# A change to a kernel

A Trainium2 kernel in raw Bass. Each change is traced through the code before it is run; then its result is given, and at the end why.

## The inputs

From the reference program:

~~~python
D_MODEL = 1024
BATCH = 1
SEQ = 256
DEPTH = 1
GRID_W = 64
HEAD_DIM = 64
NA_HEADS = 8
NA_WIN_H = 8
NA_WIN_W = 16
GQA_HEADS = 8
GQA_KV_HEADS = 2
Q_BLOCK = 128
ROPE_THETA = 10000.0
PEER_HEADS = 8
PEER_NKEYS = 128
PEER_EXPERTS = PEER_NKEYS * PEER_NKEYS
PEER_QDIM = 256
PEER_HALF = PEER_QDIM // 2
PEER_TOPK = 16
PEER_CHUNK = 128
EPS = 1e-6
NA_WIDTH = NA_HEADS * HEAD_DIM
GQA_Q_WIDTH = GQA_HEADS * HEAD_DIM
GQA_KV_WIDTH = GQA_KV_HEADS * HEAD_DIM
IN_SPLITS = (NA_WIDTH, NA_WIDTH, NA_WIDTH, GQA_Q_WIDTH, GQA_KV_WIDTH, GQA_KV_WIDTH, D_MODEL, D_MODEL)
IN_WIDTH = sum(IN_SPLITS)
IN_SPLIT_POINTS = tuple(int(p) for p in np.cumsum(IN_SPLITS)[:-1])
GDN_HEADS = 4
GDN_DK = 128
GDN_DV = 128
HG_HEADS = 4
HG_DK = 128
HG_DV = 128
GDN_QK = GDN_HEADS * GDN_DK
GDN_V = GDN_HEADS * GDN_DV
HG_K = HG_HEADS * HG_DK
HG_V = HG_HEADS * HG_DV
D_MIX = GDN_V + HG_V
D_IN = 2 * GDN_QK + 2 * GDN_V + 2 * GDN_HEADS + 2 * HG_K + 2 * HG_V
CONV_K = 4
CHUNK = 64
N_EXPERTS = 64
def setup_inputs(seed=0):
    out = dict(first_inputs(seed))
    for name, value in second_inputs(seed + 1).items():
        if name != "x":
            out[name + "_2"] = value
    return out
def setup_inputs(seed=0):
    import zlib
    import numpy as np
    out = dict(_drawn_inputs(seed))
    spreads = {}
    factors = {'norm1_w_2': 3.744,
     'gdn_norm_w_2': 34.458,
     'hg_lb_2': 8.0,
     'hg_norm_w_2': 28.356,
     'final_norm_w_2': 8.798,
     'norm2_w_2': 8.0,
     'router_bias_2': 7.302}
    for name, (base, spread) in spreads.items():
        noise = np.random.default_rng([zlib.crc32(name.encode()), seed]).standard_normal(out[name].shape)
        drawn = base * np.exp(spread * noise) if base else spread * noise
        out[name] = jnp.asarray(drawn.astype(out[name].dtype))
    for name, factor in factors.items():
        out[name] = (out[name] * factor).astype(out[name].dtype)
    return out
~~~

## The kernel

This version passes the check below. Parts that the changes do not touch are left out, as marked.

~~~python
from contextlib import ExitStack
import numpy as np
import concourse.bass as bass
from concourse import mybir
F32 = mybir.dt.float32
U32 = mybir.dt.uint32
ALU = mybir.AluOpType
ACT = mybir.ActivationFunctionType
AX = mybir.AxisListType.X
P = 128
SLOT = 2048
NS = 8
NEG = -1e30
# ... lines 14 to 20 stand in the diff
        ("rb", 64), ("fin", 1024)]
def offsets(spec):
    at, out = 0, {}
    for name, n in spec:
        out[name] = (at, n)
        at += n
    return out, at
CO, CN = offsets(CONSTS)
VO, VN = offsets(VECS)
RO, RN = offsets(ROWS)
class Lane:
    def __init__(self, sem, strict):
        self.sem, self.strict, self.n, self.items, self.seen = sem, strict, 0, [], {}
    def wait(self, *toks):
        for sem, value in toks:
            if self.seen.get(id(sem), 0) < value:
                self.items.append((sem, value, None))
                self.seen[id(sem)] = value
    def last(self):
        return (self.sem, self.n)
    def do(self, fn, *toks):
        if self.strict and self.n:
            self.wait(self.last())
        self.wait(*toks)
        self.n += 1
        self.items.append((self.sem, 1, fn))
        return (self.sem, self.n)
    def free(self, fn, *toks):
        self.wait(*toks)
        self.n += 1
        self.items.append((self.sem, 1, fn))
        return (self.sem, self.n)
    def quiet(self, fn, *toks):
        self.wait(*toks)
        self.items.append((None, 0, fn))
# ... lines 56 to 64 stand in the diff
            else:
                fn(eng).then_inc(sem, value)
class Banks:
    def __init__(self, ps, which, readers):
        self.ps, self.which, self.readers, self.at = ps, which, readers, 0
    def take(self, lane):
        b = self.which[self.at % len(self.which)]
        self.at += 1
        lane.wait(*self.readers.get(b, []))
        self.readers[b] = []
        return b, self.ps[:, b, :]
class Stream:
    def __init__(self, ring, sems):
        self.ring, self.sems, self.units = ring, sems, []
    def next(self, src):
        n = len(self.units)
        cols = src.shape[-1]
        slot = n % NS
        self.units.append([src, cols, None])
# ... lines 84 to 91 stand in the diff
            lane.dma(self.ring[:, slot * SLOT:slot * SLOT + cols], src, self.sems[slot])
class Arena:
    def __init__(self, t, size):
        self.t, self.size, self.at, self.top = t, size, 0, 0
    def __call__(self, *shape, parts=P):
        n = int(np.prod(shape))
        v = self.t[0:parts, self.at:self.at + n]
        self.at += n
        self.top = max(self.top, self.at)
        assert self.at <= self.size, (self.at, self.size)
        if len(shape) == 2:
            v = v.rearrange("p (a b) -> p a b", b=shape[1])
        elif len(shape) == 3:
            v = v.rearrange("p (a b c) -> p a b c", b=shape[1], c=shape[2])
        elif len(shape) == 4:
            v = v.rearrange("p (a b c d) -> p a b c d", b=shape[1], c=shape[2], d=shape[3])
        return v
def program(nc, I, out, dbg):
    ctx = ExitStack()
    with ctx:
        def sem(name):
            return ctx.enter_context(nc.semaphore(name))
        SIZE = 53200
# ... lines 115 to 120 stand in the diff
        A = Lane(sem("s_scalar"), True)
        G = Lane(sem("s_pool"), True)
# ... lines 123 to 129 stand in the diff
        HT = mem(8, 256)
        MOD = mem(6144)
        CST = mem(CN)
        VEC = mem(VN)
        SM = mem(256)
        base = mem.at
        def const(name):
            a, n = CO[name]
            return CST[:, a:a + n]
        def vec(name):
            a, n = VO[name]
            return VEC[:, a:a + n]
        ident, ones = const("ident"), const("ones")
        eps = const("eps")
        def row_load(name, dst, s, *toks):
            a, n = RO[name]
            A.dma(dst, I["rows"][0:1, a:a + n].to_broadcast([P, n]), s, *toks)
        A.dma(X, I["x"].rearrange("(t p) d -> p t d", p=P), s_x)
        A.dma(CST, I["consts"], s_const)
        A.dma(VEC, I["vecs"], s_vec)
        t_const, t_vec, t_x = (s_const, 16), (s_vec, 16), (s_x, 16)
        readers = {}
        rot = Banks(ps, list(range(8)), readers)
        def mm(o, lhsT, rhs, start, stop, *toks, inc=False):
            def fn(e):
                return e.matmul(o, lhsT, rhs, start=start, stop=stop)
            return T.free(fn, *toks) if inc else T.quiet(fn, *toks)
        def tr(o, in_, *toks, inc=False, n=P):
# ... lines 158 to 175 stand in the diff
            return A.do(lambda e: e.activation(o, a, f, bias=bias, scale=scale, accum_out=accum), *toks)
        def recip(o, a, *toks):
            return V.do(lambda e: e.reciprocal(o, a), *toks)
        def rsum(o, a, *toks):
            return V.do(lambda e: e.tensor_reduce(o, a, AX, ALU.add), *toks)
        def rmax(o, a, *toks):
            return V.do(lambda e: e.tensor_reduce(o, a, AX, ALU.max), *toks)
        def fence():
            toks = [x.last() for x in (T, V, A, G) if x.n]
            for x in (T, V, A, G):
                x.wait(*toks)
        def bc(a, shape):
            return a.to_broadcast(shape)
# ... lines 189 to 192 left out
        def turn(dst, src, evac, *toks):
            last = None
            for t in range(2):
                for q in range(2):
                    b, pb = rot.take(T)
                    for j in range(4):
                        c = 4 * q + j
                        tok = tr(pb[:, j * 128:(j + 1) * 128], src[:, t, c * 128:(c + 1) * 128], *toks, inc=j == 3)
                    last = evac(dst[:, 4 * q:4 * q + 4, t * 128:(t + 1) * 128],
                                pb.rearrange("p (j n) -> p j n", j=4), 4 * q, tok)
                    readers[b] = [last]
            return last
        def dump(name, ap_, *toks):
            if name in dbg:
# ... lines 207 to 209 left out
                for x in (T, V, A, G):
                    x.wait((s_dbg, 16 * dbg["n"]))
        mem.at = base
        SC = SM[:, 0:2]
        XN = mem(2, 1024)
        JK = mem(1024)
        T.wait(t_const)
        V.wait(t_const)
        A.wait(t_const)
# ... lines 219 to 222 left out
        def evac_n1(o, i, c, tok, g=n1):
            return tt(o, i, bc(g[:, c:c + 4].unsqueeze(2), [P, 4, 128]), ALU.mult, tok, t_vec)
        t_h = turn(HT, XN, evac_n1, tok)
        mem.at = base
        for x in (V, A, G, T):
            x.wait(T.last(), V.last(), A.last())
# ... lines 229 to 259 left out
        T.wait(t_h)
# ... lines 261 to 296 left out
        for t in range(2):
# ... lines 298 to 306 left out
            sin = const("sin")[:, t * 64:(t + 1) * 64].rearrange("p (a b c) -> p a b c", a=2, b=2)
            q4 = q.rearrange("p h (a b c) -> p h a b c", a=2, b=2)
            r4 = R1.rearrange("p h (a b c) -> p h a b c", a=2, b=2)
# ... lines 310 to 318 left out
            b2, pb2 = rot.take(T)
            for j in range(4):
                tr(pb[:, j * 128:(j + 1) * 128], R2[:, 2 * j:2 * j + 2, :].rearrange("p h d -> p (h d)"), tok)
            for j in range(2):
                t2 = tr(pb2[:, j * 128:(j + 1) * 128],
# ... lines 324 to 331 left out
        mem.at = mark2
# ... lines 333 to 344 left out
        def scores(i):
            kind, t, h = work[i]
            b, pb = rot6.take(T)
            lo = 64 * (h % 2)
# ... lines 349 to 356 left out
            if kind == 0:
                prev = [info[i - 2]["exp"]] if i >= 2 else []
# ... lines 359 to 362 left out
                src = s
            else:
                rmax(m, pb[:, 0:256], tok)
                src = pb[:, 0:256]
            tk = ts(m, m, -1.0, None, ALU.mult, None)
            prev = [info[i - 3]["tr"]] if i >= 3 else []
# ... lines 369 to 372 left out
        def turns(i):
# ... lines 374 to 377 left out
            prev = [info[i - 3]["pv"]] if i >= 3 else []
# ... lines 379 to 382 left out
        def values(i):
            kind, t, h = work[i]
# ... lines 385 to 392 left out
            if h == 7:
# ... lines 394 to 398 left out
                b, p2 = rot6.take(T)
# ... lines 400 to 403 left out
                V.wait(tok)
# ... lines 405 to 414 left out
        TM = mem(2, 512)
        for j in range(2):
            na, ua, ta = st.next(I["w_pa"][j])
            nb, ub, tb = st.next(I["w_pb"][j])
            for m in range(4):
# ... lines 420 to 426 left out
                t1 = TM[:, c % 2, :]
# ... lines 428 to 432 left out
        for j in range(4):
# ... lines 434 to 437 left out
            T.wait(t_mg)
# ... lines 439 to 441 left out
        mem.at = base
# ... lines 443 to 449 left out
        mem.at = base
        XN = mem(2, 1024)
        JK = mem(1024)
# ... lines 453 to 455 left out
        t_h = turn(HT, XN, lambda o, i, c, tok: evac_n1(o, i, c, tok, g=vec("n2")), tok)
        fence()
        mem.at = base
        SCR = mem(2, 16, 128)
# ... lines 460 to 472 left out
        s_sk = sem("s_sk")
        mem.at = mem_peer
# ... lines 475 to 477 left out
        for j in range(8):
            n, u, tok = st.next(I["w_q"][j])
            def cb(p, t, j=j):
                prev = [tq[j - 2]] if j >= 2 else []
# ... lines 482 to 493 left out
            V.wait(tk)
            for t_ in range(2):
                for p_ in range(2):
                    hp = 2 * j + p_
                    s, s2 = SCR[:, t_, hp, :], S2[:, 0:128]
# ... lines 499 to 501 left out
        iota = const("iota")
# ... lines 503 to 534 left out
        mem.at = mem_peer
# ... lines 536 to 540 left out
        T.wait(*[x for b in range(4) for x in readers.get(b, [])])
        g_pe, b_free, a_free = {}, {}, {}
        def build(half):
            for g in range(32):
                bo, ao = BO[:, g % 2, :, :], AO[:, g % 2, :, :]
                V.wait(*[b_free[k] for k in ((half, g - 2),) if k in b_free])
                if g < 2 and half:
                    V.wait(g_pe["last"])
# ... lines 549 to 564 left out
        acc = [ps[:, b, :] for b in range(4)]
        hid_last = []
        units = {}
# ... lines 568 to 622 left out
        mem.at = base
        SH1, SC1, G1, SH2, SC2, G2 = [MOD[:, i * 1024:(i + 1) * 1024] for i in range(6)]
        s_rw2 = sem("s_rw2")
        XN = mem(2, 1024)
        JK = mem(1024)
# ... lines 628 to 630 left out
        V.wait((s_rw2, 32))
# ... lines 632 to 641 left out
        def evac_plain(o, i, c, tok):
            return copy(o, i, tok)
        t_h = turn(HT, XN, evac_plain, tok)
        fence()
        mem.at = base
        GA = mem(2, 512)
        GB = mem(2, 512)
        IB = mem(2, 512)
        QB = mem(4, 256)
        KB = mem(4, 256)
        LF = mem(4, 256)
        QKV = mem(12, 256)
# ... lines 654 to 663 left out
        tk = tt(LBT[:, 4:8], lb[:, 4:8], LM, ALU.subtract)
        tk = act(LBT, LBT, ACT.Exp, tk)
# ... lines 666 to 671 left out
        for j in range(16):
            n, u, tok = st.next(I["w_in2"][j])
            if j < 6:
# ... lines 675 to 678 left out
                for c in (2 * j, 2 * j + 1):
# ... lines 680 to 684 left out
                    V.wait(A.last())
# ... lines 686 to 690 left out
            elif j < 10:
                def cb(p, t, j=j):
# ... lines 693 to 698 left out
                    A.wait(k)
# ... lines 700 to 711 left out
        b, pb = rot.take(T)
# ... lines 713 to 717 left out
        mem.at = mark3
# ... lines 719 to 724 left out
        tk = act(x1, pb[0:4, 256:512], ACT.Identity, bias=dt)
        readers[b] = [tk]
        act(TMP[0:4, 1, :], x1, ACT.Abs)
        act(TMP[0:4, 1, :], TMP[0:4, 1, :], ACT.Exp, scale=-1.0)
        tk = act(TMP[0:4, 1, :], TMP[0:4, 1, :], ACT.Ln, bias=const("one")[0:4, :])
# ... lines 730 to 745 left out
        tk = V.last()
        for w, (src, dst) in enumerate(((beta, BROW), (gl, GROW))):
# ... lines 748 to 755 left out
        b, pb = rot.take(T)
        for w, src in enumerate((beta, gl)):
# ... lines 758 to 761 left out
        readers[b] = [r]
        SQ = mem(8, 256)
        qk = QKV[:, 0:8, :]
        tk = act(SQ, qk, ACT.Square)
# ... lines 766 to 772 left out
        tk = ts(QKV[:, 0:4, :], QKV[:, 0:4, :], float(128) ** -0.5, None, ALU.mult, None)
        QN, KN = QKV[:, 0:4, :], QKV[:, 4:8, :]
        fence()
        mem.at = mark3 + 256 * 5 + 256 * 8
        KBT = mem(4, 256)
        tk = tt(KBT, KN, BROW, ALU.mult)
        EG = mem(4, 128)
        KPT = mem(4, 128)
        QDT = mem(4, 128)
# ... lines 782 to 784 left out
        VT = mem(2, 512)
        KTOK = mem(512)
        for q in range(3):
            b, pb = rot.take(T)
            for h in range(4):
                src = QKV[:, 8 + h, q * 128:(q + 1) * 128] if q < 2 else KN[:, h, 0:128]
# ... lines 791 to 797 left out
        tk = tt(TL, GROW[:, :, 127:128].rearrange("p a b -> p (a b)"), COL[:, 1, 0, :], ALU.subtract)
        tk = act(TL, TL, ACT.Exp, tk)
# ... lines 800 to 803 left out
        AT = mem(2, 4, 128)
        TT_ = mem(2, 4, 128)
        RT = mem(2, 4, 128)
        XX = mem(2, 4, 128)
        LMK = BROW.rearrange("p h n -> p (h n)").rearrange("p (t h n) -> p t h n", t=2, h=4)
        OA = QKV[:, 8:12, :].rearrange("p c n -> p (c n)").rearrange("p (t n) -> p t n", t=2)
        SS = TMP[:, 0:2, :].rearrange("p a n -> p (a n)")
# ... lines 811 to 826 left out
        for k in range(7):
            for t in range(2):
# ... lines 829 to 831 left out
                for h in range(4):
                    t1 = mm(pb[:, h * 128:(h + 1) * 128], LMK[:, t, h, :], TT_[:, t, h, :], True, True, tk, inc=h == 3)
# ... lines 834 to 836 left out
                b2, pb2 = rot.take(T)
                for h in range(4):
                    mm(pb[:, h * 128:(h + 1) * 128], RT[:, t, h, :], XX[:, t, h, :], True, True, r)
                    t1 = mm(pb2[:, h * 128:(h + 1) * 128], XX[:, t, h, :], RT[:, t, h, :], True, True, inc=h == 3)
# ... lines 841 to 844 left out
        VNEW = XX
        for t in range(2):
            s = slice(t * 128, (t + 1) * 128)
            if t:
                b, pb = rot.take(T)
                for h in range(4):
                    t1 = mm(pb[:, h * 128:(h + 1) * 128], KPT[:, h, :], SS[:, h * 128:(h + 1) * 128], True, True,
# ... lines 852 to 855 left out
            for h in range(4):
                t1 = mm(pb[:, h * 128:(h + 1) * 128], RT[:, t, h, :], VT[:, t, h * 128:(h + 1) * 128], True, True,
# ... lines 858 to 861 left out
            for h in range(4):
                o = pb[:, h * 128:(h + 1) * 128]
                t1 = mm(o, AT[:, t, h, :], VNEW[:, t, h, :], True, t == 0, r, inc=(t == 0 and h == 3))
                if t:
                    t1 = mm(o, QDT[:, h, :], SS[:, h * 128:(h + 1) * 128], False, True, inc=h == 3)
            r2 = copy(OA[:, t, :], pb, t1)
            readers[b] = [r2]
            if t == 0:
                b, pb = rot.take(T)
                for h in range(4):
                    t1 = mm(pb[:, h * 128:(h + 1) * 128], KTOK[:, h * 128:(h + 1) * 128], VNEW[:, 0, h, :], True, True,
# ... lines 873 to 877 left out
        mem.at = mark3 - 12 * 256
# ... lines 879 to 881 left out
        OA = OAK
        OB = mem(2, 512)
        AT = mem(2, 4, 128)
        D = mem(2, 4, 256)
        QE = mem(2, 4, 256)
        KE = mem(2, 4, 256)
        SS = mem(512)
        EB_ = mem(4, 256)
        KTOK = mem(512)
        for t in range(2):
            s = slice(t * 128, (t + 1) * 128)
            b, pb = rot.take(T)
            for h in range(4):
                t1 = mm(pb[:, h * 128:(h + 1) * 128], KB[:, h, s], QB[:, h, s], True, True, inc=h == 3)
# ... lines 896 to 900 left out
        for k in range(7):
            m = 1 << k
            nb = 1024 // (2 * m)
# ... lines 904 to 910 left out
            prev = [pe_lv[k - 2]] if k >= 2 else []
            t1 = tt(QE[:, k % 2, :, :], QB, Dk, ALU.mult, tk, *prev)
            t2 = tt(KE[:, k % 2, :, :], KB, Dk, ALU.mult, tk, *prev, L=G)
            V.wait(t2)
            for t in range(2):
                s = slice(t * 128, (t + 1) * 128)
                b, pb = rot.take(T)
                for h in range(4):
                    tk = mm(pb[:, h * 128:(h + 1) * 128], KE[:, k % 2, h, s], QE[:, k % 2, h, s], True, True,
                            t1, t2, inc=h == 3)
# ... lines 921 to 925 left out
        tk = act(EB_[:, :, 128:256], LF[:, :, 128:256], ACT.Exp, V.last())
        tk = tt(EB_[:, :, 128:256], EB_[:, :, 128:256], QB[:, :, 128:256], ALU.mult, tk)
        tk = tt(EB_[:, :, 0:128], bc(LF[:, :, 127:128], [P, 4, 128]), LF[:, :, 0:128], ALU.subtract)
        tk = act(EB_[:, :, 0:128], EB_[:, :, 0:128], ACT.Exp, tk)
        tk = tt(EB_[:, :, 0:128], EB_[:, :, 0:128], KB[:, :, 0:128], ALU.mult, tk)
        b, pb = rot.take(T)
        for h in range(4):
            t1 = tr(pb[:, h * 128:(h + 1) * 128], EB_[:, h, 0:128], tk, inc=h == 3)
        r = copy(KTOK, pb, t1)
        readers[b] = [r]
        b, pb = rot.take(T)
        for h in range(4):
            t1 = mm(pb[:, h * 128:(h + 1) * 128], KTOK[:, h * 128:(h + 1) * 128], IB[:, 0, h * 128:(h + 1) * 128],
                    True, True, r, inc=h == 3)
        t_ss = copy(SS, pb, t1)
        readers[b] = [t_ss]
        for t in range(2):
            b, pb = rot.take(T)
            for h in range(4):
                o = pb[:, h * 128:(h + 1) * 128]
                t1 = mm(o, AT[:, t, h, :], IB[:, t, h * 128:(h + 1) * 128], True, t == 0, t_ss,
                        inc=(t == 0 and h == 3))
                if t:
                    t1 = mm(o, EB_[:, h, 128:256], SS[:, h * 128:(h + 1) * 128], False, True, inc=h == 3)
            r2 = copy(OB[:, t, :], pb, t1)
# ... lines 951 to 953 left out
        mem.at = mark3 - 12 * 256 + 2048
        ON = mem(2, 1024)
        RWG = mem(640)
        JK = mem(512)
        s_rw3 = sem("s_rw3")
        row_load("gdn", RWG[:, 0:128], s_rw3)
        row_load("hg", RWG[:, 128:640], s_rw3)
        V.wait((s_rw3, 32))
        s4 = SM[:, 172:176]
        for t in range(2):
# ... lines 964 to 976 left out
            stt(ob, ob, s4[:, 0:1], RWG[:, 128:640], ALU.mult, ALU.mult)
            tok = tt(ON[:, t, 512:1024], ob, GB[:, t, :], ALU.mult)
        t_h = turn(HT, ON, evac_plain, tok)
        T.wait(t_h)
        MT = mem(2, 2, 256)
        for j in range(4):
            n, u, tok = st.next(I["w_out2"][j])
            def cb(p, t, j=j):
                c = slice(j * 256, (j + 1) * 256)
                m = MT[:, j % 2, :, :]
                r = tt(m, p, bc(G1[:, c].unsqueeze(1), [P, 2, 256]), ALU.mult, t)
                tt(X[:, :, c], X[:, :, c], m, ALU.add)
                return r
# ... lines 990 to 996 stand in the diff
        s_rw4 = sem("s_rw4")
        row_load("n2b", RWM[:, 0:1024], s_rw4)
        row_load("rb", RWM[:, 1024:1088], s_rw4)
        V.wait((s_rw4, 32))
        ts(JK, SC2, 1.0, None, ALU.add, None)
        tt(RWM[:, 0:1024], RWM[:, 0:1024], JK, ALU.mult)
# ... lines 1003 to 1010 stand in the diff
        SEL = mem(2, 64)
        GS = mem(8, 8)
        GV = mem(8)
        V8 = mem(8)
        I8 = mem(8).bitcast(U32)
        F8 = mem(8)
        OH = mem(8, 64)
        GM = mem(8)
# ... lines 1019 to 1024 stand in the diff
            for k in range(8):
                tk = mm(pb[:, 0:64], HT[:, k, t * 128:(t + 1) * 128], wr[:, k, :], k == 0, k == 7, inc=k == 7)
            sc, se = SCO[:, t, :], SEL[:, t, :]
            tk = act(sc, pb[:, 0:64], ACT.Sigmoid, tk)
            readers[b] = [tk]
            tt(se, sc, RWM[:, 1024:1088], ALU.add, tk)
            for g in range(8):
                V.free(lambda e, g=g, se=se: e.max(out=GS[:, g, :], in_=se[:, 8 * g:8 * g + 8]), V.last())
            tt(GV, GS[:, :, 0:1].rearrange("p a b -> p (a b)"), GS[:, :, 1:2].rearrange("p a b -> p (a b)"), ALU.add)
            V.do(lambda e: e.max(out=V8, in_=GV))
            V.do(lambda e: e.max_index(out=I8, in_max=V8, in_values=GV))
            copy(F8, I8)
            o4 = OH[:, 0:4, 0:8]
            tt(o4, bc(iota[:, 0:8].unsqueeze(1), [P, 4, 8]), bc(F8[:, 0:4].unsqueeze(2), [P, 4, 8]), ALU.is_equal)
            rsum(GM, o4.rearrange("p k e -> p e k"))
            ts(GM, GM, 1.0, -NEG, ALU.subtract, ALU.mult)
            e3 = EM.rearrange("p (g e) -> p g e", g=8)
            tt(e3, se.rearrange("p (g e) -> p g e", g=8), bc(GM.unsqueeze(2), [P, 8, 8]), ALU.add)
            V.do(lambda e: e.max(out=V8, in_=EM))
            V.do(lambda e: e.max_index(out=I8, in_max=V8, in_values=EM))
# ... lines 1045 to 1050 stand in the diff
            tk = ts(GT[:, t, :], EM, z1, 2.5, ALU.mult, ALU.mult)
            b, pb = rot.take(T)
# ... lines 1053 to 1141 stand in the diff
            S.emit(eng)
        @block.scalar
        def _(eng):
            A.emit(eng)
        @block.vector
        def _(eng):
            V.emit(eng)
        @block.tensor
        def _(eng):
            T.emit(eng)
        @block.gpsimd
        def _(eng):
            G.emit(eng)
def top16(V, s, s2, v0, v1, i0, i1):
    n = s.shape[-1]
    s2 = s2[:, 0:n]
# ... lines 1158 to 1162 left out
def constants():
    c = np.zeros((P, CN), np.float32)
    def put(name, v):
        a, n = CO[name]
        c[:v.shape[0], a:a + n] = v.reshape(v.shape[0], n)
# ... lines 1168 to 1175 left out
    put("level", np.stack(lv, 1))
    sel = np.zeros((4, 4, P))
    for h in range(4):
        sel[h, h] = 1
    put("sel", sel)
    inv = np.float32(10000.0) ** (-np.arange(16, dtype=np.float32) / np.float32(16))
    tok = np.arange(256)
    ar = (tok // 64).astype(np.float32)[:, None] * inv[None]
    ac = (tok % 64).astype(np.float32)[:, None] * inv[None]
    cos = np.concatenate([np.cos(ar), np.cos(ar), np.cos(ac), np.cos(ac)], 1)
    sin = np.concatenate([-np.sin(ar), np.sin(ar), -np.sin(ac), np.sin(ac)], 1)
    put("cos", cos.reshape(2, P, 64).transpose(1, 0, 2))
    put("sin", sin.reshape(2, P, 64).transpose(1, 0, 2))
# ... lines 1189 to 1194 stand in the diff
    return np.ascontiguousarray(w.reshape(K // P, P, N // n, n).transpose(2, 1, 0, 3)).reshape(N // n, P, K // P * n)
def chunks(v):
    return v.reshape(-1, P).T
def layout(x):
    d = {"x": x["x"][0], "consts": constants()}
    v = np.zeros((P, VN), np.float32)
    def put(name, a):
        o, n = VO[name]
        v[:a.shape[0], o:o + n] = a.reshape(a.shape[0], n)
    put("n1", chunks(x["norm1_g"][0]))
    put("n2", chunks(x["norm2_g"][0]))
    put("c", chunks(x["c_2"][0]))
# ... lines 1207 to 1224 left out
    d["na_bias"] = np.ascontiguousarray(bias.reshape(2, P, 8, 256).transpose(1, 0, 2, 3))
    d["w_in"] = columns(x["w_in"][0], 256)
    d["w_pa"] = columns(x["w_proj_a"][0], 512)
    d["w_pb"] = columns(x["w_proj_b"][0], 512)
    d["w_out"] = columns(x["w_out"][0], 256)
    d["w_q"] = columns(x["peer_w_q"][0], 256)
    d["subkeys"] = np.ascontiguousarray(x["peer_sub_keys"][0].transpose(3, 0, 1, 2)).reshape(P, 2048)
    u = x["peer_u"][0].reshape(P, P, 8, P).transpose(0, 3, 2, 1).reshape(P, P, 1024)
    d["peer"] = np.concatenate([u, x["peer_v"][0].reshape(P, P, 1024)], 2)
    d["b_ada"] = x["b_ada_2"]
    d["w_ada"] = np.ascontiguousarray(x["w_ada_2"][0].reshape(8, P, 3, 2048).transpose(0, 2, 1, 3))
# ... lines 1236 to 1246 stand in the diff
    import numpy as _np
    import concourse.bacc as _bacc
    from concourse import mybir as _mybir
    from concourse.bass_utils import run_bass_kernel_spmd as _run
    nc = _bacc.Bacc("TRN2", target_bir_lowering=False, num_devices=1)
    arrays, I = {}, {}
    for name, a in layout({k: _np.asarray(v) for k, v in inputs.items()}).items():
        a = _np.ascontiguousarray(a)
        arrays[f"in_{name}"] = a
        I[name] = nc.dram_tensor(f"in_{name}", a.shape, _mybir.dt.from_np(a.dtype), kind="ExternalInput").ap()
    out = nc.dram_tensor("out_0", (256, 1024), _mybir.dt.float32, kind="ExternalOutput").ap()
    program(nc, I, out, {})
    r = _run(nc, [arrays], core_ids=[0])
    return r.results[0]["out_0"].reshape(1, 256, 1024)
~~~

## The check

Each version is built for the chip and then run in the instruction-level simulator with its race detector on. The run must end, and the outputs must be finite and agree with the reference within bounds. A version can fail by a data race, a semaphore race, a deadlock, NaN or inf, wrong values, a read of memory that it has not written, or a refusal by the build. The simulator fills memory that was never written with NaN and refuses most reads of bytes that still belong to an earlier tile.

## Change 1, to the kernel above

~~~diff
--- before.py
+++ after.py
@@ -14,7 +14,7 @@
 LOW = -3e38
 EPS = 1e-6
 CONSTS = [("ident", 128), ("ones", 128), ("triu", 128), ("level", 7 * 128), ("sel", 4 * 128), ("cos", 128),
-          ("sin", 128), ("iota", 128), ("eps", 1), ("one", 1)]
+          ("sin", 128), ("iota", 128), ("eps", 1), ("one", 1), ("strict", 128), ("tok", 2)]
 VECS = [("n1", 8), ("n2", 8), ("c", 8), ("conv", 48), ("lb", 8), ("w8", 64), ("router", 512), ("alog", 1),
         ("dt", 1)]
 ROWS = [("qn", 64), ("kn", 64), ("nf", 1024), ("n1b", 1024), ("gdn", 128), ("hg", 512), ("n2b", 1024),
@@ -56,9 +56,21 @@
     def dma(self, out, in_, sem, *toks):
         self.wait(*toks)
         self.items.append((sem, 16, lambda e: e.dma_start(out, in_)))
-    def emit(self, eng):
-        for sem, value, fn in self.items:
-            if fn is None:
+    def fork(self, sem):
+        side = Lane(sem, self.strict)
+        side.seen = dict(self.seen)
+        return side
+    def choose(self, flag, zero, other):
+        self.items.append(("branch", flag, (zero.items, other.items)))
+    def emit(self, eng, items=None):
+        for sem, value, fn in self.items if items is None else items:
+            if sem == "branch":
+                word = eng.value_load(value, min_val=0, max_val=1)
+                with eng.If(word == 0):
+                    self.emit(eng, fn[0])
+                with eng.Else():
+                    self.emit(eng, fn[1])
+            elif fn is None:
                 eng.wait_ge(sem, value)
             elif sem is None:
                 fn(eng)
@@ -84,8 +96,9 @@
         return n, self.ring[:, slot * SLOT:slot * SLOT + cols], (self.sems[slot], 16 * (n // NS + 1))
     def done(self, n, *toks):
         self.units[n][2] = toks
-    def queue(self, lane):
-        for n, (src, cols, _) in enumerate(self.units):
+    def queue(self, lane, lo, hi):
+        for n in range(lo, hi):
+            src, cols, _ = self.units[n]
             slot = n % NS
             if n >= NS:
                 lane.wait(*self.units[n - NS][2])
@@ -115,6 +128,8 @@
         big = ctx.enter_context(nc.sbuf_tensor("big", [P, SIZE], F32))
         ps = ctx.enter_context(nc.psum_tensor("ps", [P, 8, 512], F32))
         gscratch = nc.dram_tensor("gscratch", [64, 256], F32, kind="Internal").ap()
+        hs = nc.dram_tensor("hscratch", [256, 1024], F32, kind="Internal").ap()
+        ys = nc.dram_tensor("yscratch", [2048, 1024], F32, kind="Internal").ap()
         mem = Arena(big, SIZE)
         T = Lane(sem("s_tensor"), False)
         V = Lane(sem("s_vector"), True)
@@ -123,7 +138,7 @@
         S = Lane(sem("s_sync"), False)
         s_const, s_x, s_vec, s_bias, s_rows = sem("s_const"), sem("s_x"), sem("s_vec"), sem("s_bias"), sem("s_rows")
         s_b, s_gst, s_out, s_dbg = sem("s_b"), sem("s_gst"), sem("s_out"), sem("s_dbg")
-        s_gb = [sem(f"s_gb{i}") for i in range(2)]
+        s_hst = sem("s_hst")
         ring = mem(NS * SLOT)
         st = Stream(ring, [sem(f"s_ring{i}") for i in range(NS)])
         X = mem(2, 1024)
@@ -158,18 +173,18 @@
             def fn(e):
                 return e.transpose(o, in_, ident[0:n, 0:n])
             return T.free(fn, *toks) if inc else T.quiet(fn, *toks)
-        def tt(o, a, b, op, *toks, L=V):
-            return L.do(lambda e: e.tensor_tensor(o, a, b, op), *toks)
-        def ts(o, a, s1, s2, op0, op1, *toks, L=V):
+        def tt(o, a, b, op, *toks, L=None):
+            return (L or V).do(lambda e: e.tensor_tensor(o, a, b, op), *toks)
+        def ts(o, a, s1, s2, op0, op1, *toks):
             if op1 is None:
-                return L.do(lambda e: e.tensor_scalar(o, a, s1, None, op0), *toks)
-            return L.do(lambda e: e.tensor_scalar(o, a, s1, s2, op0, op1), *toks)
+                return V.do(lambda e: e.tensor_scalar(o, a, s1, None, op0), *toks)
+            return V.do(lambda e: e.tensor_scalar(o, a, s1, s2, op0, op1), *toks)
         def stt(o, a, s, b, op0, op1, *toks):
             return V.do(lambda e: e.scalar_tensor_tensor(out=o, in0=a, scalar=s, in1=b, op0=op0, op1=op1), *toks)
-        def copy(o, a, *toks, L=V):
+        def copy(o, a, *toks, L=None):
             if L is A:
                 return A.do(lambda e: e.activation(o, a, ACT.Copy), *toks)
-            return L.do(lambda e: e.tensor_copy(o, a), *toks)
+            return (L or V).do(lambda e: e.tensor_copy(o, a), *toks)
         def act(o, a, f, *toks, bias=0.0, scale=1.0, accum=None):
             if accum is None:
                 return A.do(lambda e: e.activation(o, a, f, bias=bias, scale=scale), *toks)
@@ -990,7 +1005,176 @@
             st.done(n, toks_(u, tok, 8, HT, cb))
         dump("xc", X, V.last())
         fence()
+        def by_slots():
+            XG = mem(4, 1024)
+            XT = mem(2, 8, 128)
+            SL = mem(2, 256)
+            HD = mem(2, 256)
+            HX = mem(2, 2, 128)
+            YB = mem(3, 1024)
+            gate = LIST
+            rots = Banks(ps, list(range(8)), readers)
+            s_g = [sem(f"s_gather{i}") for i in range(4)]
+            s_s = [sem(f"s_scatter{i}") for i in range(3)]
+            t0 = V.do(lambda e: e.memset(XG, 0.0))
+            got, xt, hx, t_tr, t_up, t_hd, t_ht, t_dn = {}, {}, {}, {}, {}, {}, {}, {}
+            def gather(e_):
+                G.wait(t0, *([t_tr[e_ - 4]] if e_ >= 4 else []))
+                G.items.append((s_g[e_ % 4], 16, lambda e: e.indirect_dma_start(
+                    XG[:, e_ % 4, :], None, hs, bass.IndirectOffsetOnAxis(ap=GI[:, e_:e_ + 1], axis=0),
+                    bounds_check=255, oob_is_err=False)))
+            def turn_in(e_):
+                b1, p1 = rots.take(T)
+                b2, p2 = rots.take(T)
+                for k in range(8):
+                    o = (p1 if k < 4 else p2)[:, (k % 4) * 128:(k % 4 + 1) * 128]
+                    t1 = tr(o, XG[:, e_ % 4, k * 128:(k + 1) * 128], (s_g[e_ % 4], 16 * (e_ // 4 + 1)), inc=k % 4 == 3)
+                    if k == 3:
+                        th = t1
+                t_tr[e_] = t1
+                prev = [t_up[e_ - 2]] if e_ >= 2 else []
+                ra = copy(XT[:, e_ % 2, 0:4, :], p1.rearrange("p (k n) -> p k n", k=4), th, *prev, L=A)
+                rv = copy(XT[:, e_ % 2, 4:8, :], p2.rearrange("p (k n) -> p k n", k=4), t1, *prev)
+                readers[b1], readers[b2] = [ra], [rv]
+                xt[e_] = (ra, rv)
+            def up(e_):
+                b, pb = rots.take(T)
+                for q in range(2):
+                    n, u, tok = st.next(I["wgu"][e_, q])
+                    w = u.rearrange("p (k n) -> p k n", k=4)
+                    for k in range(4):
+                        t1 = mm(pb, XT[:, e_ % 2, 4 * q + k, :], w[:, k, :], q == 0 and k == 0, q == 1 and k == 3, tok,
+                                *xt[e_], inc=k == 3)
+                    st.done(n, t1)
+                t_up[e_] = t1
+                prev = [t_hd[e_ - 2]] if e_ >= 2 else []
+                r = act(SL[:, e_ % 2, :], pb[:, 0:256], ACT.Silu, t1, *prev)
+                prev = [t_ht[e_ - 2]] if e_ >= 2 else []
+                r = stt(HD[:, e_ % 2, :], SL[:, e_ % 2, :], gate[:, e_, 2:3], pb[:, 256:512], ALU.mult, ALU.mult, r,
+                        *prev)
+                readers[b] = [r]
+                t_hd[e_] = r
+            def turn_hidden(e_):
+                b, pb = rots.take(T)
+                for k in range(2):
+                    t1 = tr(pb[:, k * 128:(k + 1) * 128], HD[:, e_ % 2, k * 128:(k + 1) * 128], t_hd[e_], inc=k == 1)
+                t_ht[e_] = t1
+                prev = [t_dn[e_ - 2]] if e_ >= 2 else []
+                r = copy(HX[:, e_ % 2, :, :], pb[:, 0:256].rearrange("p (k n) -> p k n", k=2), t1, *prev, L=A)
+                readers[b] = [r]
+                hx[e_] = r
+            def down(e_):
+                n, u, tok = st.next(I["wd"][e_])
+                w = u.rearrange("p (k n) -> p k n", k=2)
+                outs_ = []
+                for c in range(2):
+                    b, pb = rots.take(T)
+                    for k in range(2):
+                        t1 = mm(pb, HX[:, e_ % 2, k, :], w[:, k, c * 512:(c + 1) * 512], k == 0, k == 1, tok, hx[e_],
+                                inc=k == 1)
+                    prev = [(s_s[e_ % 3], 16 * (e_ // 3))] if e_ >= 3 else []
+                    r = copy(YB[:, e_ % 3, c * 512:(c + 1) * 512], pb, t1, *prev, L=V if c else A)
+                    readers[b] = [r]
+                    outs_.append(r)
+                t_dn[e_] = t1
+                st.done(n, t1)
+                G.wait(*outs_)
+                G.items.append((s_s[e_ % 3], 16, lambda e: e.indirect_dma_start(
+                    ys, bass.IndirectOffsetOnAxis(ap=SI[:, e_:e_ + 1], axis=0), YB[:, e_ % 3, :], None,
+                    bounds_check=2047, oob_is_err=False)))
+            for e_ in range(3):
+                gather(e_)
+            turn_in(0)
+            for i in range(65):
+                if i < 64:
+                    up(i)
+                if i >= 1:
+                    turn_hidden(i - 1)
+                if i + 1 < 64:
+                    if i + 3 < 64:
+                        gather(i + 3)
+                    turn_in(i + 1)
+                if i >= 1:
+                    down(i - 1)
+            mem.at = mem_ways
+            YL = mem(4, 2, 1024)
+            s_y = [sem(f"s_y{i}") for i in range(4)]
+            for x in (A, V):
+                x.wait(*[(s_s[i], 16 * len(range(i, 64, 3))) for i in range(3)], T.last(), A.last(), V.last())
+            yv = ys.rearrange("(t p k) d -> k p t d", p=P, k=8)
+            yt = {}
+            for k in range(8):
+                A.dma(YL[:, k % 4, :, :], yv[k], s_y[k % 4], *([yt[k - 4]] if k >= 4 else []))
+                tok = (s_y[k % 4], 16 * (k // 4 + 1))
+                yt[k] = copy(ROUT, YL[:, 0, :, :], tok) if k == 0 else tt(ROUT, ROUT, YL[:, k % 4, :, :], ALU.add, tok)
+        def densely():
+            GX = mem(2, 4, 256)
+            SL = mem(2, 2, 256)
+            HD = mem(2, 2, 256)
+            EG_ = 4
+            rotm = Banks(ps, [4, 5, 6, 7], readers)
+            s_gb = [sem(f"s_gb{i}") for i in range(2)]
+            last_use = {}
+            t_hd = {}
+            t_dn = {}
+            def up(e_):
+                (na, ua, ta), (nb, ub, tb) = st.next(I["wgu"][e_, 0]), st.next(I["wgu"][e_, 1])
+                if e_ % EG_ == 0:
+                    q = e_ // EG_
+                    src = gscratch[e_:e_ + EG_, :].unsqueeze(0).to_broadcast([P, EG_, 256])
+                    G.dma(GX[:, q % 2, :, :], src, s_gb[q % 2], *([last_use[q - 2]] if q >= 2 else []))
+                wa, wb = [u.rearrange("p (k n) -> p k n", k=4) for u in (ua, ub)]
+                pbs = []
+                for g in range(2):
+                    b, pb = rotm.take(T)
+                    for m in range(2):
+                        for k in range(8):
+                            w = wa if k < 4 else wb
+                            t1 = mm(pb[:, m * 256:(m + 1) * 256], w[:, k % 4, (2 * g + m) * 128:(2 * g + m + 1) * 128],
+                                    HT[:, k, :], k == 0, k == 7, ta, tb, inc=(m == 1 and k == 7))
+                    pbs.append((b, pb, t1))
+                st.done(na, t1)
+                st.done(nb, t1)
+                (bg, pg, t1), (bu, pu, t2) = pbs
+                sl, hd = SL[:, e_ % 2, :, :], HD[:, e_ % 2, :, :]
+                prev = [t_hd[e_ - 2]] if e_ >= 2 else []
+                r = act(sl, pg.rearrange("p (m n) -> p m n", m=2), ACT.Silu, t1, *prev)
+                readers[bg] = [r]
+                prev = [t_dn[e_ - 2]] if e_ >= 2 else []
+                r = tt(hd, sl, pu.rearrange("p (m n) -> p m n", m=2), ALU.mult, r, t2, *prev)
+                readers[bu] = [r]
+                q = e_ // EG_
+                r = tt(hd, hd, bc(GX[:, q % 2, e_ % EG_, :].unsqueeze(1), [P, 2, 256]), ALU.mult,
+                       (s_gb[q % 2], 16 * (q // 2 + 1)))
+                last_use[q] = r
+                t_hd[e_] = r
+            def down(e_):
+                nd, ud, td = st.next(I["wd"][e_])
+                w = ud.rearrange("p (k n) -> p k n", k=2)
+                hd = HD[:, e_ % 2, :, :]
+                for t in range(2):
+                    for c in range(2):
+                        for k in range(2):
+                            t1 = mm(acc[2 * t + c], hd[:, k, t * 128:(t + 1) * 128], w[:, k, c * 512:(c + 1) * 512],
+                                    e_ == 0 and k == 0, e_ == 63 and k == 1, td, t_hd[e_],
+                                    inc=(t == 1 and c == 1 and k == 1))
+                st.done(nd, t1)
+                t_dn[e_] = t1
+            for e_ in range(65):
+                if e_ < 64:
+                    up(e_)
+                if e_ >= 1:
+                    down(e_ - 1)
+            for t in range(2):
+                for c in range(2):
+                    copy(ROUT[:, t, c * 512:(c + 1) * 512], acc[2 * t + c], T.last())
         mem.at = base
+        LIST = mem(64, 4)
+        GI = mem(64).bitcast(U32)
+        SI = mem(64).bitcast(U32)
+        FLAG = mem(1)
+        FLI = mem(1).bitcast(mybir.dt.int32)
+        mem_branch = mem.at
         XN = mem(2, 1024)
         RWM = mem(1024 + 64)
         JK = mem(1024)
@@ -1003,8 +1187,8 @@
         for t in range(2):
             rstd(SC[:, t:t + 1], X[:, t, :], 1024, JK, V.last())
             stt(XN[:, t, :], X[:, t, :], SC[:, t:t + 1], RWM[:, 0:1024], ALU.mult, ALU.mult)
-            tok = tt(XN[:, t, :], XN[:, t, :], SH2, ALU.add)
-        t_h = turn(HT, XN, evac_plain, tok)
+            tok_xn = tt(XN[:, t, :], XN[:, t, :], SH2, ALU.add)
+        t_h = turn(HT, XN, evac_plain, tok_xn)
         T.wait(t_h)
         wr = vec("router").rearrange("p (k n) -> p k n", k=8)
         SCO = mem(2, 64)
@@ -1019,6 +1203,12 @@
         EM = mem(64)
         GT = mem(2, 64)
         GTT = mem(256)
+        MS, RK, PM = mem(2, 64), mem(2, 64), mem(2, 64)
+        RH = mem(2, 64, 4)
+        PH = mem(8, 128)
+        INV = mem(64)
+        SHS = mem(2, 256)
+        SHH = mem(2, 256)
         z1 = SM[:, 176:177]
         for t in range(2):
             b, pb = rot.take(T)
@@ -1045,6 +1235,7 @@
             copy(F8, I8)
             tt(OH, bc(iota[:, 0:64].unsqueeze(1), [P, 8, 64]), bc(F8.unsqueeze(2), [P, 8, 64]), ALU.is_equal)
             rsum(EM, OH.rearrange("p k e -> p e k"))
+            copy(MS[:, t, :], EM)
             tt(EM, EM, sc, ALU.mult)
             rsum(z1, EM)
             recip(z1, z1)
@@ -1053,89 +1244,124 @@
             tk = tr(pb[0:64, 0:128], GT[:, t, :], tk, inc=True)
             t_gt = copy(GTT[0:64, t * 128:(t + 1) * 128], pb[0:64, 0:128], tk)
             readers[b] = [t_gt]
-        G.dma(gscratch, GTT[0:64, :], s_gst, t_gt)
         dump("gt", GT, t_gt)
+        A.dma(gscratch, GTT[0:64, :], s_gst, t_gt)
+        A.dma(hs.rearrange("(t p) d -> p t d", p=P), XN, s_hst, tok_xn)
+        TOK, strict = const("tok"), const("strict")
+        for t in range(2):
+            V.do(lambda e, t=t: e.tensor_tensor_scan(RK[:, t, :], ones[:, 0:64], MS[:, t, :], 0.0, ALU.mult, ALU.add))
+            tt(RK[:, t, :], RK[:, t, :], MS[:, t, :], ALU.subtract)
+            tok8 = SM[:, 177:178]
+            ts(tok8, TOK[:, t:t + 1], 8.0, None, ALU.mult, None)
+            r4 = RH[:, t, :, :]
+            tt(r4[:, :, 0:1], bc(TOK[:, t:t + 1].unsqueeze(1), [P, 64, 1]), bc(ones[:, 0:1].unsqueeze(1), [P, 64, 1]),
+               ALU.mult)
+            ts(r4[:, :, 1:2], RK[:, t, :].unsqueeze(2), tok8, None, ALU.add, None)
+            copy(r4[:, :, 2:3], GT[:, t, :].unsqueeze(2))
+            tk = copy(r4[:, :, 3:4], bc(ones[:, 0:1].unsqueeze(1), [P, 64, 1]))
+        b, pb = rot.take(T)
+        mm(pb[:, 0:64], strict, MS[:, 0, :], True, True, tk)
+        mm(pb[:, 64:128], ones, MS[:, 0, :], True, False)
+        mm(pb[:, 64:128], strict, MS[:, 1, :], False, True)
+        mm(pb[:, 128:192], ones, MS[:, 0, :], True, False)
+        t1 = mm(pb[:, 128:192], ones, MS[:, 1, :], False, True, inc=True)
+        rmax(FLAG, pb[:, 128:192], t1)
+        ts(FLAG, FLAG, 128.5, None, ALU.is_gt, None)
+        t_flag = copy(FLI, FLAG)
+        ts(PM, pb[:, 0:128].rearrange("p (t e) -> p t e", t=2), 1.0, None, ALU.add, None)
+        tk = V.last()
+        readers[b] = [tk]
+        tt(PM, PM, MS, ALU.mult)
+        ts(PM, PM, -1.0, None, ALU.add, None)
+        bl, pl = rot.take(T)
+        ph = []
+        for e_ in range(64):
+            for t in range(2):
+                n = 2 * e_ + t
+                d = PH[:, n % 8, :]
+                prev = [ph[n - 8]] if n >= 8 else []
+                tk = V.free(lambda e, d=d, t=t, e_=e_: e.tensor_scalar(d, iota, PM[:, t, e_:e_ + 1], None,
+                                                                       ALU.is_equal), V.last(), *prev)
+                t1 = mm(pl[:, 4 * e_:4 * e_ + 4], d, RH[:, t, e_, :], t == 0, t == 1, tk, inc=True)
+                ph.append(t1)
+        r = copy(LIST, pl[:, 0:256].rearrange("p (e w) -> p e w", w=4), t1)
+        readers[bl] = [r]
+        ts(INV.unsqueeze(2), LIST[:, :, 3:4], -4096.0, 4096.0, ALU.mult, ALU.add)
+        tt(GI.unsqueeze(2), LIST[:, :, 0:1], INV.unsqueeze(2), ALU.add)
+        t_list = tt(SI.unsqueeze(2), LIST[:, :, 1:2], INV.unsqueeze(2), ALU.add)
+        wgu = [st.next(I["wsgu"][i]) for i in range(2)]
+        nd, ud, td = st.next(I["wsd"])
+        pbs = []
+        for m in range(4):
+            if m % 2 == 0:
+                b, pb = rot.take(T)
+                pbs.append((b, pb))
+            for k in range(8):
+                w = wgu[k // 4][1].rearrange("p (k n) -> p k n", k=4)
+                t1 = mm(pb[:, (m % 2) * 256:(m % 2 + 1) * 256], w[:, k % 4, m * 128:(m + 1) * 128], HT[:, k, :],
+                        k == 0, k == 7, wgu[k // 4][2], inc=(m % 2 == 1 and k == 7))
+        st.done(wgu[0][0], t1)
+        st.done(wgu[1][0], t1)
+        r = act(SHS, pbs[0][1].rearrange("p (m n) -> p m n", m=2), ACT.Silu, t1)
+        readers[pbs[0][0]] = [r]
+        r = tt(SHH, SHS, pbs[1][1].rearrange("p (m n) -> p m n", m=2), ALU.mult, r)
+        readers[pbs[1][0]] = [r]
+        w = ud.rearrange("p (k n) -> p k n", k=2)
+        for t in range(2):
+            for c in range(2):
+                b, pb = rot.take(T)
+                for k in range(2):
+                    t1 = mm(pb, SHH[:, k, t * 128:(t + 1) * 128], w[:, k, c * 512:(c + 1) * 512], k == 0, k == 1,
+                            td, r, inc=k == 1)
+                s_ = slice(c * 512, (c + 1) * 512)
+                r2 = tt(JK[:, s_], pb, G2[:, s_], ALU.mult, t1)
+                readers[b] = [r2]
+                tt(X[:, t, s_], X[:, t, s_], JK[:, s_], ALU.add)
+        st.done(nd, t1)
+        A.wait((s_hst, 16), (s_gst, 16))
         fence()
-        mem.at = base
-        GX = mem(2, 4, 256)
-        SL = mem(2, 2, 256)
-        HD = mem(2, 2, 256)
-        EG_ = 4
-        G.wait((s_gst, 16))
-        rotm = Banks(ps, [4, 5, 6, 7], readers)
-        T.wait(*[x for b in range(4) for x in readers.get(b, [])])
-        last_use = {}
-        t_hd = {}
-        t_dn = {}
-        downs = {}
-        def up(e_):
-            wg, wu, wd = (I["wg"][e_], I["wu"][e_], I["wd"][e_]) if e_ < 64 else (I["wsg"], I["wsu"], I["wsd"])
-            ng, ug, tg = st.next(wg)
-            nu, uu, tu = st.next(wu)
-            nd, ud, td = st.next(wd)
-            downs[e_] = (nd, ud, td)
-            if e_ < 64 and e_ % EG_ == 0:
-                q = e_ // EG_
-                src = gscratch[e_:e_ + EG_, :].unsqueeze(0).to_broadcast([P, EG_, 256])
-                G.dma(GX[:, q % 2, :, :], src, s_gb[q % 2], *([last_use[q - 2]] if q >= 2 else []))
-            pbs = []
-            for n, u, tk in ((ng, ug, tg), (nu, uu, tu)):
-                w = u.rearrange("p (k n) -> p k n", k=8)
-                b, pb = rotm.take(T)
-                for m in range(2):
-                    for k in range(8):
-                        t1 = mm(pb[:, m * 256:(m + 1) * 256], w[:, k, m * 128:(m + 1) * 128], HT[:, k, :],
-                                k == 0, k == 7, tk, inc=(m == 1 and k == 7))
-                st.done(n, t1)
-                pbs.append((b, pb, t1))
-            (bg, pg, t1), (bu, pu, t2) = pbs
-            sl, hd = SL[:, e_ % 2, :, :], HD[:, e_ % 2, :, :]
-            prev = [t_hd[e_ - 2]] if e_ >= 2 else []
-            r = act(sl, pg.rearrange("p (m n) -> p m n", m=2), ACT.Silu, t1, *prev)
-            readers[bg] = [r]
-            prev = [t_dn[e_ - 2]] if e_ >= 2 else []
-            r = tt(hd, sl, pu.rearrange("p (m n) -> p m n", m=2), ALU.mult, r, t2, *prev)
-            readers[bu] = [r]
-            if e_ < 64:
-                q = e_ // EG_
-                r = tt(hd, hd, bc(GX[:, q % 2, e_ % EG_, :].unsqueeze(1), [P, 2, 256]), ALU.mult,
-                       (s_gb[q % 2], 16 * (q // 2 + 1)))
-                last_use[q] = r
-            t_hd[e_] = r
-        def down(e_):
-            nd, ud, td = downs[e_]
-            w = ud.rearrange("p (k n) -> p k n", k=2)
-            hd = HD[:, e_ % 2, :, :]
-            for t in range(2):
-                for c in range(2):
-                    for k in range(2):
-                        t1 = mm(acc[2 * t + c], hd[:, k, t * 128:(t + 1) * 128], w[:, k, c * 512:(c + 1) * 512],
-                                e_ == 0 and k == 0, e_ == 64 and k == 1, td, t_hd[e_],
-                                inc=(t == 1 and c == 1 and k == 1))
-            st.done(nd, t1)
-            t_dn[e_] = t1
-        for e_ in range(66):
-            if e_ < 65:
-                up(e_)
-            if e_ >= 1:
-                down(e_ - 1)
-        fence()
-        mem.at = base
+        for x in (T, V, G, S):
+            x.wait((s_hst, 16), (s_gst, 16), V.last(), T.last(), A.last())
+        n0 = len(st.units)
+        mem.at = mem_branch
+        ROUT = mem(2, 1024)
+        mem_ways = mem.at
+        main, before = (T, V, A, G, S), list(st.units)
+        sides = {}
+        for way in ("slots", "dense"):
+            T, V, A, G, S = [x.fork(sem(f"s_{way}_{n}")) for x, n in zip(main, "TVAGS")]
+            st.units = list(before)
+            readers.clear()
+            mem.at = mem_ways
+            if way == "slots":
+                by_slots()
+            else:
+                densely()
+            toks = [x.last() for x in (T, V, A) if x.n]
+            for x in (T, V, A, G, S):
+                x.wait(*toks)
+            st.queue(S, n0 + NS, len(st.units))
+            S.wait(*toks)
+            sides[way] = (T, V, A, G, S)
+        T, V, A, G, S = main
+        st.queue(S, 0, n0 + NS)
+        for x, a_, b_ in zip(main, sides["slots"], sides["dense"]):
+            x.wait(t_flag)
+            x.choose(FLI[0:1, 0:1], a_, b_)
+        readers.clear()
+        mem.at = mem_ways
         XM = mem(2, 1024)
         RWF = mem(1024)
         JK = mem(1024)
         s_rw5 = sem("s_rw5")
         row_load("fin", RWF, s_rw5)
         for t in range(2):
-            for c in range(2):
-                s = slice(c * 512, (c + 1) * 512)
-                tt(XM[:, t, s], acc[2 * t + c], G2[:, s], ALU.mult, T.last())
+            tt(XM[:, t, :], ROUT[:, t, :], G2, ALU.mult)
             tk = tt(X[:, t, :], X[:, t, :], XM[:, t, :], ALU.add)
             rstd(SC[:, t:t + 1], X[:, t, :], 1024, JK, tk)
             tk = stt(XM[:, t, :], X[:, t, :], SC[:, t:t + 1], RWF, ALU.mult, ALU.mult, (s_rw5, 16))
         A.dma(out.rearrange("(t p) d -> p t d", p=P), XM, s_out, tk)
         A.wait((s_out, 16))
-        st.queue(S)
         block = ctx.enter_context(nc.Block())
         @block.sync
         def _(eng):
@@ -1189,6 +1415,8 @@
     put("iota", np.tile(np.arange(P, dtype=np.float32), (P, 1)))
     put("eps", np.full((P, 1), EPS))
     put("one", np.ones((P, 1)))
+    put("strict", (t > s).astype(np.float32))
+    put("tok", np.arange(256, dtype=np.float32).reshape(2, P).T)
     return c
 def columns(w, n):
     K, N = w.shape
@@ -1236,11 +1464,11 @@
     w = x["w_in_2"][0]
     d["w_in2"] = columns(np.concatenate([w[:, :2048], w[:, 2056:]], 1), 256)
     d["w_out2"] = columns(x["w_out_2"][0], 256)
-    for n, k in (("wg", "w_gate_2"), ("wu", "w_up_2")):
-        d[n] = np.ascontiguousarray(x[k][0].reshape(64, 8, P, 256).transpose(0, 2, 1, 3)).reshape(64, P, 2048)
+    gu = np.concatenate([x["w_gate_2"][0], x["w_up_2"][0]], 2)
+    d["wgu"] = np.ascontiguousarray(gu.reshape(64, 2, 4, P, 512).transpose(0, 1, 3, 2, 4)).reshape(64, 2, P, 2048)
+    gu = np.concatenate([x["ws_gate_2"][0], x["ws_up_2"][0]], 1)
+    d["wsgu"] = np.ascontiguousarray(gu.reshape(2, 4, P, 512).transpose(0, 2, 1, 3)).reshape(2, P, 2048)
     d["wd"] = np.ascontiguousarray(x["w_down_2"][0].reshape(64, 2, P, 1024).transpose(0, 2, 1, 3)).reshape(64, P, 2048)
-    d["wsg"] = columns(x["ws_gate_2"][0], 256)[0]
-    d["wsu"] = columns(x["ws_up_2"][0], 256)[0]
     d["wsd"] = columns(x["ws_down_2"][0], 1024)[0]
     return d
 def kernel(**inputs):
~~~

### Trace

1. Hunks in diff order.
 - `CONSTS` gains `strict` (128) and `tok` (2), so CN grows by 130 words.
 - `Lane` gains `fork` and `choose`; `emit` handles a `"branch"` item with `value_load`, `If` and `Else`.
 - `Stream.queue` takes `lo, hi`.
 - DRAM scratch `hs` and `ys` are added, `s_hst` is added, and `s_gb` moves into `densely`.
 - `tt`, `ts`, `copy` look up `V` at call time.
 - New `by_slots` (XG, XT, SL, HD, HX, YB, YL, gathers, scatters) and `densely` (old expert loop, banks 0-3 as `acc`).
 - New LIST, GI, SI, FLAG, FLI at `base`; `tok_xn`; MS, RK, PM, RH, PH, INV, SHS, SHH.
 - Slot lists are built on the PE, and the shared expert moves ahead of the branch.
 - Waits on T, V, G, S; two forked sides; `choose`; the final norm reads `ROUT`.
 - The trailing `st.queue(S)` goes; `strict` and `tok` are filled; the weights become `wgu`, `wsgu`.

2. Arena space. Words up to `base`: ring 16384, X 2048, HT 2048, MOD 6144, CN 2178 + 130 = 2308, VN 658, SM 256, total 29846 as far as the printed `mem` calls show. LIST 256, GI 64, SI 64, FLAG 1, FLI 1 bring `mem_branch` to 30232, and ROUT brings `mem_ways` to 32280. `by_slots` adds 4096 + 2048 + 512 + 512 + 512 + 3072 = 10752, reaching 43032 of 53200. YL alone is 8192, and `densely` takes 2048 + 1024 + 1024. No overflow here.

3. Late binding. Are helpers tied to the main lanes while a side is traced? `T, V, A, G, S = [x.fork(...)...]` rebinds the variables of `program`, and `mm`, `act` and `copy` read those variables when called. `(L or V)` repairs the old default argument. Side instructions therefore go into side lanes.

4. Ranks and lists. `tensor_tensor_scan` with ones, MS, mult and add gives a running count; subtracting MS makes it exclusive, so ranks run 0 to 7. `tok8` plus rank gives row `8*token + rank`, at most 2047. `yv` reads row `(t*128 + p)*8 + k`, the same numbering. An empty slot has column 3 equal to 0, so INV is 4096 and both indices exceed their bounds checks (255 and 2047). XG is memset before the gathers and an empty slot's gate is 0. Values of `strict` rest on `t > s`, whose definitions are left out; the name and `PM` use fit an exclusive prefix count.

5. PSUM groups on bank `pl`. For e_ = 0 the pair is start at t = 0, stop at t = 1, into columns 0-3; e_ = 1 uses columns 4-7. Could the second start damage the first group? The Trainium skill's PSUM page says a `first_mm` matmul clears bits over the bank, not data, and the earlier group is already closed. The groups run one after another, down to e_ = 63 in columns 252-255. This holds. PH has 8 slots, and `ph[n - 8]` guards reuse: n = 8 waits for matmul 0, n = 127 for matmul 119.

6. Ring order across the sides. Units n0 to n0+7 are fetched once for both branches, so the sequences must agree. `by_slots` takes wgu[0,0], wgu[0,1], wgu[1,0], wgu[1,1], wd[0], wgu[2,0], wgu[2,1], wd[1]; `densely` takes `up(0)`, `up(1)`, `down(0)`, `up(2)`, `down(1)`, the same eight. Each side starts from `list(before)`, so slot numbers and ring semaphore values agree too. The remaining units are queued on each side's S from `n0 + NS`, each waiting on that side's own `done` tokens. Consistent.

7. The wait that is put on S. The lines are:
 `for x in (T, V, G, S):`
 ` x.wait((s_hst, 16), (s_gst, 16), V.last(), T.last(), A.last())`.
 Where does this land in S's instruction list? `Lane.wait` appends at once: `self.items.append((sem, value, None))`. Ring loads get into S only through `Stream.queue`, which calls `lane.dma`. The main call is `st.queue(S, 0, n0 + NS)`, which stands after the loop over the two ways, so after this wait. In the old code the sole visible call was `st.queue(S)` at the end, with no earlier wait on S.

8. Might another call fill the ring earlier? `queue(self, lane, lo, hi)` now needs three arguments, so an unchanged call in the old form would raise an error. The changed lines contain only the side call `st.queue(S, n0 + NS, len(st.units))` and the main one. The side call begins at n0 + NS and goes into forked lanes, which run inside the branch. Nothing printed loads units 0 to n0-1 ahead of the wait. `fence` covers only `(T, V, A, G)`, so it puts nothing on S either.

9. Run S by hand. `S.emit(eng)` walks the list in order. Item 0 is `wait_ge(s_hst, 16)`, then `s_gst`, then the lane totals of V, T and A at the branch point. Only after these come the DMA of unit 0 into slot 0 with `s_ring0`, then unit 1, and so on. The lane totals are nonzero, and `S.seen` is empty beforehand, so none of the waits is skipped.

10. Do those waits need the ring? The shared expert takes `wgu = [st.next(I["wsgu"][i]) ...]`, and its matmuls carry `wgu[k // 4][2]`, a token `(self.sems[slot], 16 * (n // NS + 1))`. T issues `wait_ge` on that ring semaphore, and the last such matmul increments `s_tensor`, which is counted in `T.last()`. The ring semaphore is raised only by DMAs issued by S. So S waits for T's total, and T waits for S's DMA: a closed cycle.

11. Is the cycle met even sooner? T meets a ring unit much earlier: `n, u, tok = st.next(I["w_q"][j])`, and `w_pa` before it. T stalls at its first streamed weight, where V and A stall behind it. `s_hst` is raised by `A.dma(hs..., s_hst, tok_xn)`, whose data comes from X after those matmuls, so S's very first item can never be met. No schedule escapes: a queue's wait blocks the items behind it, and the order of S's list is fixed.

12. Remaining places. Main lanes after the branch: each side ends with `x.wait(*toks)` over T, V, A, so ROUT is complete before main V reads it. `G.items.append` for scatters uses `s_s`, and the final readers wait `16 * len(range(i, 64, 3))`, that is 22, 21, 21 DMAs. Scatter reuse `16 * (e_ // 3)` is per slot, one semaphore each, as the DMA page asks. Whether `value_load` and `If` are accepted on every engine is builder behaviour; the Trainium skill does not say.

13. Weighing. The cycle between S's leading waits and the ring loads behind them is certain on every run and comes at the first streamed weight, before any branch is taken. A build refusal, over the branch construct for one, could still precede it, and no printed line shows one. The forecast is a deadlock: the sync queue waits for the whole front of the program before it loads the first weight.

Verdict before the run: it deadlocks (chance of passing: 3 in 100).

### Result

The version deadlocked.

~~~text
DeadlockException: Deadlock detected!
simulate(): machine quiescent with 42 timeline(s) still parked — deadlock:
  core 0 I-17648: parked on SemWait { wait: SyncWait { sync_type: semaphore, id: 100, ant_name: Some("s_tensor"), wait_mode: sem_ge_imm, wait_value: Some(23), wait_reg: None }, receive_overhead_ns: 8 }
  core 0 I-3203: parked on SemWait { wait: SyncWait { sync_type: semaphore, id: 100, ant_name: Some("s_tensor"), wait_mode: sem_ge_imm, wait_value: Some(7), wait_reg: None }, receive_overhead_ns: 7 }
  core 0 I-55: parked on SemWait { wait: SyncWait { sync_type: semaphore, id: 114, ant_name: Some("s_hst"), wait_mode: sem_ge_imm, wait_value: Some(16), wait_reg: None }, receive_overhead_ns: 0 }
  core 0 I-681: parked on SemWait { wait: SyncWait { sync_type: semaphore, id: 100, ant_name: Some("s_tensor"), wait_mode: sem_ge_imm, wait_value: Some(5), wait_reg: None }, receive_overhead_ns: 8 }
  core 0 I-8205: parked on SemWait { wait: SyncWait { sync_type: semaphore, id: 115, ant_name: Some("s_ring0"), wait_mode: sem_ge_imm, wait_value: Some(16), wait_reg: None }, receive_overhead_ns: 29 }
[cut]
~~~

## Why change 1 failed

Another version passed the same check. Against the failing version:

~~~diff
--- before.py
+++ after.py
@@ -1320,7 +1320,7 @@
         st.done(nd, t1)
         A.wait((s_hst, 16), (s_gst, 16))
         fence()
-        for x in (T, V, G, S):
+        for x in (T, V, G):
             x.wait((s_hst, 16), (s_gst, 16), V.last(), T.last(), A.last())
         n0 = len(st.units)
         mem.at = mem_branch
@@ -1338,7 +1338,7 @@
             else:
                 densely()
             toks = [x.last() for x in (T, V, A) if x.n]
-            for x in (T, V, A, G, S):
+            for x in (T, V, A, G):
                 x.wait(*toks)
             st.queue(S, n0 + NS, len(st.units))
             S.wait(*toks)
~~~

The sync queue waits before it has loaded any ring unit. `Lane.wait` appends at once, and `for x in (T, V, G, S):` puts `x.wait((s_hst, 16), (s_gst, 16), ...)` on S while its list holds no ring load. The ring loads follow only at `st.queue(S, 0, n0 + NS)`. So S parks first on `s_hst` >= 16; I-55 in the message is likely that wait. T parks on the first ring unit, `s_ring0` >= 16 (likely I-8205), which only S raises. `s_hst` is raised by `A.dma(hs...)`, which needs `XN`, computed long after the streamed matmuls. The cycle closes; the `s_tensor` waits are engines stuck behind T.

The first hunk takes S out of that loop. The second removes another cycle of the same kind, never reached in this run: in each side, `x.wait(*toks)` included S before `st.queue(S, n0 + NS, len(st.units))`, so S would wait for the side's end before loading units that T needs to reach it. The retained `S.wait(*toks)` stands after the loads. The two hunks together cure the fault rather than silence the check.

The order is in the code's own semaphores, so a chip would hang too: the Trainium skill's hang page lists unsatisfiable semaphore waits as a cause. Not run on a chip.

The trace in hindsight. The forecast was right, and steps 7 to 11 reached the cause: S's waits precede every ring load. Step 6 is false where it closes the side loads with "Consistent": in each side `for x in (T, V, A, G, S): x.wait(*toks)` comes before `st.queue(S, n0 + NS, len(st.units))`, so side S waits for the side's final T, V and A totals before loading unit n0 + 8. Step 12's "each side ends with `x.wait(*toks)`" is wrong for S: its queue follows. This second deadlock was missed; the passing version lacks it. The result and the passing run settle the doubt over `value_load` and `If`: the build accepted them. Step 4 relied on left-out definitions behind `t > s`.

To carry over. When a change adds waits to a lane whose loads are queued later in the tracing code, list the items in append order and check that no wait ahead of the loads depends on work those loads feed, in every forked lane as well.
